# A change to a kernel

A Trainium2 kernel in Tile for eight cores. Each change is traced through the code before it is run; then its result is given, and at the end why.

## The inputs

From the reference program:

~~~python
D_MODEL = 1024
BATCH = 1
SEQ = 512
DEPTH = 1
DEC_BATCH = 1
DEC_SEQ = 512
PAST_LEN = 128
PLE_DIM = 256
M_HEADS = 4
M_QK = 128
M_V = 256
M_CHUNK = 64
M_CONV = 5
A_HEADS = 8
A_NOPE = 128
A_ROPE = 64
A_V = 128
Q_LORA = 256
KV_LORA = 256
ROPE_THETA = 10000.0
Q_BLOCK = 128
D_FF = -(-(8 * D_MODEL) // (3 * 256)) * 256
EPS = 1e-6
M_QK_W = 2 * M_HEADS * M_QK
M_V_W = M_HEADS * M_V
M_GATE_W = 4 * M_HEADS
MERGE_W = 2 * D_MODEL
IN_SIZES = (M_QK_W, M_V_W, M_V_W, M_GATE_W, Q_LORA, KV_LORA, A_ROPE, MERGE_W)
IN_W = M_QK_W + 2 * M_V_W + M_GATE_W + Q_LORA + KV_LORA + A_ROPE + MERGE_W
kernel_name = "hybrid_mlstm_mla_encoder"
_drawn_inputs = setup_float32
def setup_float32(seed: int = 0) -> dict:
    key = jax.random.key(0)
    ks = jax.random.split(key, 32)
    def nrm(k, shape, scale):
        return jax.random.normal(k, shape, jnp.float32) * scale
    def gain(k, shape):
        return 1.0 + 0.05 * jax.random.normal(k, shape, jnp.float32)
    i_bias = nrm(ks[10], (DEPTH, 2 * M_HEADS), 0.1)
    f_bias = 3.0 + nrm(ks[11], (DEPTH, 2 * M_HEADS), 0.5)
    return {
        "x_prompt": nrm(ks[0], (BATCH, SEQ, D_MODEL), 1.0),
        "x_sample": nrm(ks[1], (DEC_BATCH, DEC_SEQ, D_MODEL), 1.0),
        "p_prompt": nrm(ks[2], (DEPTH, BATCH, SEQ, PLE_DIM), 1.0),
        "p_sample": nrm(ks[3], (DEPTH, DEC_BATCH, DEC_SEQ, PLE_DIM), 1.0),
        "g_mix": gain(ks[4], (DEPTH, D_MODEL)),
        "w_in": nrm(ks[5], (DEPTH, D_MODEL, IN_W), D_MODEL ** -0.5),
        "b_gate": jnp.concatenate([i_bias, f_bias], axis=-1),
        "conv_w": nrm(ks[6], (DEPTH, M_CONV, M_QK_W), M_CONV ** -0.5),
        "g_mhead": gain(ks[7], (DEPTH, M_V_W)),
        "w_mo": nrm(ks[8], (DEPTH, M_V_W, D_MODEL), M_V_W ** -0.5),
        "g_q": gain(ks[9], (DEPTH, Q_LORA)),
        "w_uq": nrm(ks[12], (DEPTH, Q_LORA, A_HEADS * (A_NOPE + A_ROPE)), Q_LORA ** -0.5),
        "g_kv": gain(ks[13], (DEPTH, KV_LORA)),
        "w_ukv": nrm(ks[14], (DEPTH, KV_LORA, A_HEADS * (A_NOPE + A_V)), KV_LORA ** -0.5),
        "w_ao": nrm(ks[15], (DEPTH, A_HEADS * A_V, D_MODEL), (A_HEADS * A_V) ** -0.5),
        "w_out": nrm(ks[16], (DEPTH, D_MODEL, D_MODEL), D_MODEL ** -0.5),
        "g_ffn": gain(ks[17], (DEPTH, D_MODEL)),
        "w_gate": nrm(ks[18], (DEPTH, D_MODEL, D_FF), D_MODEL ** -0.5),
        "w_up": nrm(ks[19], (DEPTH, D_MODEL, D_FF), D_MODEL ** -0.5),
        "w_down": nrm(ks[20], (DEPTH, D_FF, D_MODEL), D_FF ** -0.5),
        "w_ple": nrm(ks[21], (DEPTH, PLE_DIM, D_MODEL), PLE_DIM ** -0.5),
        "w_ple_gate": nrm(ks[22], (DEPTH, D_MODEL, D_MODEL), D_MODEL ** -0.5),
        "g_final": gain(ks[23], (D_MODEL,)),
    }
def setup_float32(seed=0):
    import zlib
    import numpy as np
    out = dict(_drawn_inputs(seed))
    spreads = {}
    factors = {'g_mhead': 17.293, 'g_q': 8.0, 'g_kv': 8.0, 'g_ffn': 6.006}
    for name, (base, spread) in spreads.items():
        noise = np.random.default_rng([zlib.crc32(name.encode()), seed]).standard_normal(out[name].shape)
        drawn = base * np.exp(spread * noise) if base else spread * noise
        out[name] = __import__('jax').numpy.asarray(drawn.astype(out[name].dtype))
    for name, factor in factors.items():
        out[name] = (out[name] * factor).astype(out[name].dtype)
    return out
def setup_inputs():
    return {k: jnp.asarray(v).astype(jnp.bfloat16) for k, v in setup_float32(0).items()}
~~~

## The kernel

This version passes the check below. Parts that the changes do not touch are left out, as marked.

~~~python
import math
import numpy as np
import concourse.bass as bass
from concourse import mybir
from concourse.libnrt import PhysicalAddress, get_dma_mask_from_physical, logical_to_physical_core_id
bf = mybir.dt.bfloat16
f16 = mybir.dt.float16
f32 = mybir.dt.float32
ALU = mybir.AluOpType
AF = mybir.ActivationFunctionType
AX = mybir.AxisListType
RG = [list(range(8))]
OQK, OV, OO, OG, OCQ, OKR, OGM = 0, 1024, 2048, 3072, 3088, 3600, 3664
LNC = math.log(0.25 * 128 ** -0.5)
SCALE = 192 ** -0.5
BIG = 1.0e4
NW = (5, 6, 2)
NSQ = 704
FIN = [[(1,), (2, 3), (4, 5), (6, 7)], [(1,), (2, 3), (4, 5), (6, 7)]]
def input_shard_spec():
    tok = ("core_a", "core_b", "hbm")
    grp = ("core_b", "hbm")
    return {
        "p_prompt": (None, None, tok, None),
        "p_sample": (None, None, tok, None),
        "w_uq": (None, None, grp),
        "w_ukv": (None, None, grp),
        "g_mhead": (None, grp),
    }
# ... lines 30 to 56 left out
def kernel(tc, ins, outs):
    nc = tc.nc
    V, S, G, T = nc.vector, nc.scalar, nc.gpsimd, nc.tensor
# ... lines 60 to 62 left out
    w_in = ins["w_in"][0].rearrange("(c p) n -> p c n", p=128)
    bl = lambda b: slice(b * 128, b * 128 + 128)
    def rows(n):
        return ins[n][0].rearrange("(c p) n -> p c n", p=128)
    with tc.tile_pool(name="keep", bufs=1) as kp, \
         tc.tile_pool(name="wtsa", bufs=1) as wpa, \
         tc.tile_pool(name="psum", bufs=1, space=bass.MemoryType.PSUM) as pp:
        def ps_a(shape, dt=f32):
            return pp.tile(shape, dt, name="pa", tag="pa", bufs=2)
        def ps_m(shape, dt=f32):
            return pp.tile(shape, dt, name="pm", tag="pm", bufs=2)
        def ps_f(shape, dt=f32):
            return pp.tile(shape, dt, name="pf", tag="pf", bufs=2)
        def tr_ps(shape, dt=f16):
            return pp.tile(shape, dt, name="tr", tag="tr", bufs=2)
        halfs = kp.tile([128, 8], f32, name="halfs")
        V.memset(halfs[:], -0.5)
        zer = kp.tile([128, 1], f16, name="zer")
        V.memset(zer[:], 0.0)
        lnc = kp.tile([128, 1], f32, name="lnc")
        V.memset(lnc[:], LNC)
        def rstd(out, ss, n, mul, eps):
            V.tensor_scalar(out, ss, mul, eps, ALU.mult, ALU.add)
            G.tensor_tensor(out=out, in0=out, in1=halfs[:, 0:n], op=ALU.pow)
        asp2 = tc.tile_pool(name="stA2", bufs=1, side="right")
        ap = asp2.__enter__()
        asp1 = tc.tile_pool(name="stA1", bufs=1, side="right")
        a1 = asp1.__enter__()
        asp0 = tc.tile_pool(name="stA0", bufs=1)
        a0 = asp0.__enter__()
        S.preload_act_table_set("natural_log_exp_and_others")
        x = a0.tile([128, 4, 1024], bf, name="x")
# ... lines 95 to 100 left out
        tri = kp.tile([128, 4, 128], f16, name="tri")
        S.dma_start(out=tri[:, 3], in_=tri_d[:, 384:512])
        gx = kp.tile([8, 128], bf, name="gx")
        S.dma_start(out=gx[:], in_=ins["g_mix"][0].rearrange("(c p) -> c p", p=128))
        vr = ap.tile([14, 128], bf, name="vr")
        vr2 = ap.tile([18, 128], bf, name="vr2")
        bg = ap.tile([128, 16], bf, name="bg")
        sel = ap.tile([128, 6], f32, name="sel")
        rk = ap.tile([128, 2, 128], f16, name="rk")
        rp = a0.tile([128, 2, 512], f16, name="rp")
        mk = ap.tile([128, 256], f16, name="mk")
        maskf, maskb = mk[:, 0:128], mk[:, 128:256]
        po = kp.tile([128, 256], bf, name="po")
        xo = kp.tile([128, 1024], bf, name="xo")
        wpl = kp.tile([128, 2, 1024], bf, name="wpl")
        wv = a0.tile([128, 8, 272], bf, name="wv")
        nc.sync.dma_start(out=wv[:, :, 0:256], in_=w_in[:, :, bass.ds(grp * 256 + OV, 256)])
        nc.sync.dma_start(out=wv[:, :, 256:272], in_=w_in[:, :, OG:OG + 16])
        wc = a0.tile([128, 8, 320], bf, name="wc")
        for i in range(2):
            nc.sync.dma_start(out=wc[:, 4 * i:4 * i + 4], in_=w_in[:, 4 * i:4 * i + 4, bass.ds((grp // 2) * 256 + OCQ, 320)])
        wqk = a0.tile([128, 2, 8, 128], bf, name="wqk")
# ... lines 123 to 129 left out
        wuq = ap.tile([128, 2, 384], bf, name="wuq")
        wukv = ap.tile([128, 2, 512], bf, name="wukv")
        nc.sync.dma_start(out=wuq[:], in_=ins["w_uq"][0].rearrange("(c p) n -> p c n", p=128))
        nc.sync.dma_start(out=wukv[:], in_=ins["w_ukv"][0].rearrange("(c p) n -> p c n", p=128))
        wo = a1.tile([128, 8, 256], bf, name="wo")
# ... lines 135 to 139 left out
        wgm = a1.tile([128, 2, 8, 256], bf, name="wgm")
        idb = kp.tile([128, 128], bf, name="idb")
# ... lines 142 to 146 left out
        def release(n=99):
            while parked and n:
                n -= 1
                dst, src, first = parked.pop(0)
                G.tensor_copy(dst[0:1, 0, 0:1], first)
                nc.sync.dma_start(out=dst, in_=src)
        def wtile(src, first=None, park=2):
# ... lines 154 to 159 left out
            t = wpool[j].tile([128, 8, 512], bf, name="wt", tag="wt", bufs=NW[j])
# ... lines 161 to 173 left out
        o_send = kp.tile([128, 8, 2, 64], f16, name="o_send")
        o_recv = kp.tile([128, 8, 2, 64], f16, name="o_recv")
        h_send = kp.tile([128, 8, 2, 64], f16, name="h_send")
        h_recv = kp.tile([128, 8, 2, 64], f16, name="h_recv")
        g_send = kp.tile([128, 8, 4, 64], f16, name="g_send")
        g_recv = kp.tile([128, 8, 4, 64], f16, name="g_recv")
        c_send = ap.tile([128, 3, 256], f16, name="c_send")
        c_all = a0.tile([128, 4, 3, 256], f16, name="c_all")
# ... lines 182 to 184 left out
        def a2a(out, in_, sem, then=lambda: None):
            inc = cc.remote_dma_broadcast_einops(out[:].rearrange("p r h t -> p r (h t)"), in_[:].rearrange("p s h t -> p s (h t)"),
                                                 remote_sem=sem, rearrange="R P S F -> S P R F")
            then()
            cc.wait_inc(sem, inc, acquire=[out[:]])
        order = tc.manual_schedule(engines={mybir.EngineType.PE, mybir.EngineType.DVE, mybir.EngineType.Activation, mybir.EngineType.Pool, mybir.EngineType.SP})
        order.__enter__()
        wmt = kp.tile([128, 128], f16, name="wmt")
        V.memset(wmt[:], 0.0)
        wps = ps_m([128, 128])
        def warm(n):
            for _ in range(n):
                T.matmul(wps[:], lhsT=wmt[:], rhs=wmt[:], start=True, stop=True)
        warm(28)
        G.dma_start(out=sel[:], in_=sel_d[bass.ds(grp * 128, 128), :])
        G.dma_start(out=rk[:], in_=rk_d[bass.ds((pid % 2) * 256, 256), :].rearrange("(b p) f -> p b f", b=2))
        G.dma_start(out=bg[:], in_=ins["b_gate"][0:1, :].to_broadcast([128, 16]))
        V.tensor_copy(idb[:], tri[:, 3])
        gmixv = kp.tile([128, 8], f32, name="gmixv")
        gx_ps = ps_m([128, 8], bf)
        T.transpose(gx_ps[:], gx[:], idb[0:8, 0:8])
        hT = a1.tile([128, 8, 512], f16, name="hT")
        ssx = [ap.tile([128, 2], f32, name=f"ssx{b}") for b in range(4)]
        rsx = [ap.tile([128, 1], f32, name=f"rsx{b}") for b in range(4)]
        dgx = [a0.tile([128, 128], f16, name=f"dgx{b}") for b in range(4)]
        v1 = ap.tile([128, 4, 256], f16, name="v1")
        gt = ap.tile([128, 4, 16], f32, name="gt")
        pvs, tps = {}, {}
        def square(b):
            sq = a0.tile([128, 1024], bf, name="sq")
            S.activation(out=sq[:, 0:NSQ], in_=x[:, b, 0:NSQ], func=AF.Square, scale=1.0 / 32, accum_out=ssx[b][:, 0:1])
        def square2(b):
            sq = a0.tile([128, 1024 - NSQ], bf, name="sqv")
            V.scalar_tensor_tensor(out=sq[:], in0=x[:, b, NSQ:], scalar=1.0 / 1024, in1=x[:, b, NSQ:], op0=ALU.mult, op1=ALU.mult, accum_out=ssx[b][:, 1:2])
        def rs(b):
            V.tensor_scalar(rsx[b][:], ssx[b][:, 0:1], ssx[b][:, 1:2], 1e-6, ALU.add, ALU.add)
            G.tensor_tensor(out=rsx[b][:], in0=rsx[b][:], in1=halfs[:, 0:1], op=ALU.pow)
        def diag(b, E=V):
            E.tensor_scalar(dgx[b][:], idh, rsx[b][:], 1.0, ALU.mult, ALU.mult)
        def trans(b):
            tps[b] = tr_ps([128, 4, 128], f32), (ps_a if b % 2 else ps_f)([128, 4, 128])
            for c in range(8):
                T.matmul(tps[b][c // 4][:, c % 4], lhsT=x[:, b, c * 128:c * 128 + 128], rhs=dgx[b][:], start=True, stop=True)
        def evac(b, i, act=False):
            if act:
                for c in range(4):
                    S.activation(out=hT[:, 4 * i + c, bl(b)], in_=tps[b][i][:, c], func=AF.Copy, scale=gmixv[:, 4 * i + c:4 * i + c + 1])
            else:
                V.tensor_tensor(out=hT[:, 4 * i:4 * i + 4, bl(b)], in0=tps[b][i][:], in1=gmixv[:, 4 * i:4 * i + 4].unsqueeze(2).to_broadcast([128, 4, 128]), op=ALU.mult)
        def vproj(b):
            pvs[b] = ps_m([128, 272])
            for k in range(8):
                T.matmul(pvs[b][:], lhsT=hT[:, k, bl(b)], rhs=wv[:, k], start=k == 0, stop=k == 7)
        def vevac(b):
            V.tensor_tensor(out=gt[:, b], in0=pvs[b][:, 256:272], in1=bg[:], op=ALU.add)
            S.copy(out=v1[:, b], in_=pvs[b][:, 0:256])
        for b in range(4):
            square(b)
        square2(0)
        rs(0)
        V.tensor_copy(gmixv[:], gx_ps[:])
        square2(1)
        diag(0)
        trans(0)
        rs(1)
        diag(1, G)
        warm(8)
        trans(1)
        square2(2)
        evac(0, 0)
        rs(2)
        diag(2, G)
        warm(6)
        trans(2)
        square2(3)
        rs(3)
        diag(3, G)
        evac(0, 1)
        evac(1, 1, True)
        evac(1, 0)
        warm(4)
        trans(3)
        vproj(0)
        evac(2, 0)
        evac(2, 1, True)
        evac(3, 0)
        evac(3, 1, True)
        vproj(1)
        vevac(0)
        vevac(1)
        uu = ap.tile([128, 2, 516], f16, name="uu")
        G.memset(uu[:, :, 0:2], 0.0)
        G.memset(uu[:, :, 514:516], 0.0)
        qr = ap.tile([128, 2, 512], f16, name="qr")
        G.memset(qr[:], 0.0)
        G.dma_start(out=vr[10:12], in_=ins["g_q"][0].rearrange("(c p) -> c p", p=128))
        G.dma_start(out=vr[12:14], in_=ins["g_kv"][0].rearrange("(c p) -> c p", p=128))
        G.dma_start(out=vr2[0:8], in_=ins["g_ffn"][0].rearrange("(c p) -> c p", p=128))
        G.dma_start(out=vr2[8:10], in_=ins["g_mhead"][0].rearrange("(c p) -> c p", p=128))
        G.dma_start(out=vr2[10:18], in_=ins["g_final"][:].rearrange("(c p) -> c p", p=128))
        vt = kp.tile([128, 32], f32, name="vt")
        vt_ps = tr_ps([128, 32], bf)
        cw, gffn, gmh, gfin = vt[:, 0:10], vt[:, 14:22], vt[:, 22:24], vt[:, 24:32]
        dg = a1.tile([128, 10, 128], bf, name="dg")
        def diags(r):
            for j in r:
                V.tensor_scalar(dg[:, j], idb[:], cw[:, j:j + 1], None, ALU.mult)
        ssc = ap.tile([128, 2], f32, name="ssc")
        rsc = ap.tile([128, 2], f32, name="rsc")
        pc = [ps_a([128, 320]), ps_f([128, 320])]
        for k in range(8):
            for i in range(2):
                T.matmul(pc[i][:], lhsT=hT[:, k, bass.ds((pid % 2) * 256 + 128 * i, 128)], rhs=wc[:, k], start=k == 0, stop=k == 7)
        for i in range(2):
            sq = ap.tile([128, 256], bf, name="sqh", bufs=2)
            S.activation(out=sq[:], in_=pc[i][:, 0:256], func=AF.Square, accum_out=ssc[:, i:i + 1])
        rstd(rsc[:], ssc[:], 2, 1.0 / 256, 1e-6)
        kt = ap.tile([128, 2, 2, 64], f32, name="kt")
        cn = ap.tile([128, 2, 384], f16, name="cn")
        halves = lambda t: t.rearrange("p (h f) -> p h f", h=2)
        for i in range(2):
            kr = pc[i][:, 256:320]
            V.tensor_tensor(out=kt[:, i, 0], in0=kr, in1=rk[:, i, 0:64], op=ALU.mult)
            V.tensor_tensor(out=halves(kt[:, i, 1]), in0=halves(kr)[:, ::-1], in1=halves(rk[:, i, 64:128]), op=ALU.mult)
        for i in range(2):
            V.tensor_tensor(out=cn[:, i, 256:384].rearrange("p (d f) -> p d f", d=2), in0=kt[:, i, 0].unsqueeze(1).to_broadcast([128, 2, 64]),
                            in1=kt[:, i, 1].unsqueeze(1).to_broadcast([128, 2, 64]), op=ALU.add)
        vproj(2)
        V.tensor_scalar(cn[:, 0, 0:256], pc[0][:, 0:256], rsc[:, 0:1], None, ALU.mult)
        S.activation(out=cn[:, 1, 0:256], in_=pc[1][:, 0:256], func=AF.Copy, scale=rsc[:, 1:2])
        vevac(2)
        vproj(3)
        T.transpose(vt_ps[:, 0:14], vr[:], idb[0:14, 0:14])
        T.transpose(vt_ps[:, 14:32], vr2[:], idb[0:18, 0:18])
        V.tensor_copy(vt[:], vt_ps[:])
        gc = kp.tile([128, 3], f32, name="gc")
        V.memset(gc[:, 2:3], 1.0)
        V.tensor_scalar(gc[:, 0:2], vt[:, 10:12], sel[:, 4:5], SCALE, ALU.mult, ALU.mult)
        V.scalar_tensor_tensor(out=gc[:, 0:2], in0=vt[:, 12:14], scalar=sel[:, 5:6], in1=gc[:, 0:2], op0=ALU.mult, op1=ALU.add)
        tp = tr_ps([128, 2, 3, 128])
        for i in range(2):
            for c in range(3):
                T.transpose(tp[:, i, c], cn[:, i, bl(c)], idh)
        vevac(3)
        lf = gt[:, :, 8:16]
        e1 = ap.tile([128, 4, 8], f32, name="e1")
        V.scalar_tensor_tensor(out=e1[:], in0=lf, scalar=-1.0, in1=lf, op0=ALU.mult, op1=ALU.max)
        S.activation(out=e1[:], in_=e1[:], func=AF.Exp, scale=-1.0)
        S.activation(out=e1[:], in_=e1[:], func=AF.Ln, bias=1.0)
        S.preload_act_table_set("exp_and_others")
        for i in range(2):
            V.tensor_tensor(out=c_send[:, :, bl(i)], in0=tp[:, i], in1=gc[:].unsqueeze(2).to_broadcast([128, 3, 128]), op=ALU.mult)
        def qkproj(i):
            ps = ps_f([128, 512])
            for k in range(8):
                T.matmul(ps[:], lhsT=wqk[:, i, k], rhs=hT[:, k], start=k == 0, stop=k == 7)
            S.copy(out=uu[:, i, 2:514], in_=ps[:])
        qkproj(0)
        qkproj(1)
        order.__exit__(None, None, None)
        for arm in tc.SwitchCoreId([mybir.EngineType.Pool]):
            me = arm.logical % 8
            for i in range(1, 4):
                to = me // 4 * 4 + (me + i) % 4
                dst = logical_to_physical_core_id(arm.logical - me + to, arm.node_id_4, trn_type="TRN2")
                pa = PhysicalAddress.from_phys(dst, node_id=arm.node_id_4)
                mask = get_dma_mask_from_physical(arm.pa.phys, dst)
                cc.remote_dma(c_all[:, me % 4], c_send[:], remote_sem=c_sem, pid=pa.pnc, routing_id=pa.rid, dma_engine_mask=mask)
        order = tc.manual_schedule(engines={mybir.EngineType.PE, mybir.EngineType.DVE, mybir.EngineType.Activation, mybir.EngineType.Pool, mybir.EngineType.SP})
        order.__enter__()
        V.tensor_copy(c_all[:, bass.ds(grp, 1)], c_send[:].unsqueeze(1))
        cc.wait_inc(c_sem, 48, acquire=[c_all[:]])
        held = c_send[0:1, 0, 0:1]
        G.tensor_copy(wgm[0:1, 0, 0, 0:1], held)
        nc.sync.dma_start(out=wgm[:, 0], in_=w_in[:, :, bass.ds(grp * 256 + OGM, 256)])
        nc.sync.dma_start(out=wgm[:, 1], in_=w_in[:, :, bass.ds(grp * 256 + (OGM + 1024), 256)])
        pre = []
        for wn, n in (("w_ao", 0), ("w_ao", 1), ("w_mo", 0), ("w_mo", 1), ("w_out", 0)):
            pre.append(wtile(rows(wn)[:, :, n * 512:n * 512 + 512], held))
        ahead.extend(pre)
        wukv4 = wukv[:].rearrange("p c (h t f) -> p c h t f", h=2, t=2)
        wuq4 = wuq[:].rearrange("p c (h f) -> p c h f", h=2)
        wqr = ap.tile([128, 2, 2, 2, 64], bf, name="wqr")
        G.tensor_copy(wqr[:, 0], wuq4[:, :, :, 128:192])
        for i in range(2):
            G.tensor_copy(wqr[:, 1, :, :, 32 * i:32 * i + 32], wuq4[:, :, :, 160 - 32 * i:192 - 32 * i])
        qk = ap.tile([128, 2, 512], f16, name="qk")
        def conv_mm(i):
            pcv = ps_f([128, 512])
            for j in range(5):
                T.matmul(pcv[:], lhsT=dg[:, 5 * i + j], rhs=uu[:, i, j:j + 512], start=j == 0, stop=j == 4)
            th = ap.tile([128, 512], f16, name="th", tag="t512", bufs=2)
            S.activation(out=th[:], in_=pcv[:], func=AF.Tanh, scale=0.5)
            return pcv, th
        def conv_ev(i, pt):
            V.scalar_tensor_tensor(out=qk[:, i], in0=pt[1][:], scalar=1.0, in1=pt[0][:], op0=ALU.add, op1=ALU.mult)
        V.scalar_tensor_tensor(out=lf, in0=lf, scalar=0.0, in1=e1[:], op0=ALU.min, op1=ALU.subtract)
        g4 = ap.tile([128, 4, 4, 4], f32, name="g4")
        gsel = ap.tile([128, 4, 4], f32, name="gsel")
        V.tensor_tensor(out=g4[:].rearrange("p b x h -> p (b x) h"), in0=gt[:].rearrange("p b (x h) -> p (b x) h", h=4),
                        in1=sel[:, 0:4].unsqueeze(1).to_broadcast([128, 16, 4]), op=ALU.mult)
        V.tensor_reduce(out=gsel[:].rearrange("p b x -> p (b x)"), in_=g4[:].rearrange("p b x h -> p (b x) h"), axis=AX.X, op=ALU.add)
        lfh = ap.tile([128, 2, 2, 4], f16, name="lfh")
        lfs = gsel[:, :, 2:4].rearrange("p b d -> p d b")
        V.tensor_copy(lfh[:, 0], lfs)
        V.tensor_tensor(out=lfh[:, 1], in0=lfs, in1=lfh[:, 0], op=ALU.subtract)
        diags(range(10))
        Fps = ps_m([128, 2, 4])
        for d in range(2):
            for i in range(2):
                T.matmul(Fps[:, d], lhsT=(trib if d else trif), rhs=lfh[:, i, d], start=i == 0, stop=False, skip_group_check=True)
            for n in (1, 2, 3):
                for i in range(2):
                    o, r = (slice(n, 4), slice(0, 4 - n)) if d == 0 else (slice(0, 4 - n), slice(n, 4))
                    T.matmul(Fps[:, d, o], lhsT=onesc, rhs=lfh[:, i, d, r], start=False, stop=n == 3 and i == 1, skip_group_check=True)
        Fc = ap.tile([128, 2, 4], f32, name="Fc")
        ccol = ap.tile([128, 2, 4], f32, name="ccol")
        cbc = ap.tile([128, 2, 4], f32, name="cbc")
        V.tensor_copy(Fc[:], Fps[:])
        V.tensor_tensor(out=ccol[:], in0=gsel[:, :, 0:2].rearrange("p b d -> p d b"), in1=Fc[:], op=ALU.subtract)
        chl = ap.tile([128, 2, 2, 4], f16, name="chl")
        V.tensor_copy(chl[:, 0], ccol[:])
        V.tensor_tensor(out=chl[:, 1], in0=ccol[:], in1=chl[:, 0], op=ALU.subtract)
        V.tensor_scalar(cbc[:], ccol[:], LNC, None, ALU.add)
        blk4 = lambda t: t.unsqueeze(1).to_broadcast([128, 4, 128])
        kms = []
        for d in range(2):
            km = ap.tile([128, 4, 128], f32, name="km", bufs=2)
            G.tensor_tensor(out=km[:], in0=blk4(trif if d == 0 else trib), in1=ccol[:, d].unsqueeze(2).to_broadcast([128, 4, 128]), op=ALU.mult)
            G.tensor_tensor(out=km[:], in0=km[:], in1=blk4(maskb if d else maskf), op=ALU.subtract)
            kms.append(km)
        c_of = lambda k0, k: c_all[:, k0:k0 + 2, k]
        krT = ap.tile([128, 4, 128], f16, name="krT")
        MM = [ap.tile([128, 512], f32, name=f"M{d}") for d in range(2)]
        def scan(d):
            cb = ps_m([128, 512])
            for b in range(4):
                for i in range(2):
                    T.matmul(cb[:, bl(b)], lhsT=chl[:, i, d, b:b + 1].to_broadcast([128, 128]), rhs=idh, start=i == 0, stop=i == 1)
            rv = (lambda t: t[:, ::-1]) if d else (lambda t: t[:, :])
            V.tensor_tensor_scan(out=rv(MM[d]), data0=zer[:].to_broadcast([128, 512]), data1=rv(cb), initial=0.0, op0=ALU.add, op1=ALU.max)
        emn = ap.tile([128, 4, 2], f32, name="emn")
        em = ap.tile([128, 2, 4], f32, name="em")
        ejs = []
        def dist():
            for d in range(2):
                mt = ap.tile([128, 4, 128], f32, name="mt", bufs=2)
                G.tensor_tensor(out=mt[:], in0=MM[d][:].rearrange("p (b t) -> p b t", b=4), in1=blk4(trib if d else trif), op=ALU.mult)
                G.tensor_tensor(out=kms[d][:], in0=mt[:], in1=kms[d][:], op=ALU.subtract)
            for d in range(2):
                ej = ap.tile([128, 4, 128], f32, name="mt", bufs=2)
                G.tensor_tensor(out=ej[:], in0=MM[d][:].rearrange("p (b t) -> p b t", b=4), in1=blk4(idh), op=ALU.mult)
                ejs.append(ej)
        o1 = ap.tile([128, 4, 256], f16, name="o1")
        def ogate(b):
            ps = ps_f([128, 256])
            for k in range(8):
                T.matmul(ps[:], lhsT=hT[:, k, bl(b)], rhs=wo[:, k], start=k == 0, stop=k == 7)
            yield
            S.activation(out=o1[:, b], in_=ps[:], func=AF.Tanh, scale=0.5)
            G.tensor_scalar(o1[:, b], o1[:, b], 1.0, 1.0, ALU.add, ALU.mult)
        def mgate(m):
            ps = ps_f([128, 512])
            for k in range(8):
                T.matmul(ps[:], lhsT=wgm[:, m // 2, k, bl(m % 2)], rhs=hT[:, k], start=k == 0, stop=k == 7)
                if k == 3:
                    yield
            yield
            S.activation(out=g_send[:, :, m], in_=ps[:].rearrange("p (s t) -> p s t", s=8), func=AF.Tanh, scale=0.5)
        fills = []
        def start_fill(gen):
            fills.append(gen)
        def fill(n=1):
            for _ in range(n):
                while fills:
                    try:
                        next(fills[0])
                        break
                    except StopIteration:
                        fills.pop(0)
        qn = ap.tile([128, 2, 512], f16, name="qn")
        kn = ap.tile([128, 2, 512], f16, name="kn")
        va = ap.tile([128, 4, 256], f16, name="va")
        Wd = [ap.tile([128, 4, 512], f16, name=f"W{d}") for d in range(2)]
        def wrange(d, j):
            return (0, 128 * j) if d else (128 * j + 128, 512)
        def woff(d):
            for j in range(4):
                lo, hi = wrange(d, j)
                if hi > lo:
                    S.activation(out=Wd[d][:, j, lo:hi], in_=MM[d][:, lo:hi], func=AF.Exp, scale=-1.0, bias=cbc[:, d, j:j + 1])
        def wdiag(d):
            w = Wd[d][:]
            diag = bass.AP(w.tensor, w.offset, [w.ap[0], [640, 4], [1, 128]])
            S.activation(out=diag, in_=kms[d][:], func=AF.Exp, scale=-1.0, bias=lnc[:])
        def proj2(ps_, w, dst, E, k0):
            ps = ps_([128, 512])
            for k in range(2):
                T.matmul(ps[:], lhsT=w(k), rhs=c_of(k0, k), start=k == 0, stop=k == 1)
            (E.copy if E is S else E.tensor_copy)(out=dst, in_=ps[:])
        pT = [ap.tile([128, 4, 512], f16, name="pT", tag="pT", bufs=2) for _ in range(2)]
        sps, prs, nms, tpp, pps = {}, {}, {}, {}, {}
        def att_s(i):
            h, b = i // 4, i % 4
            ps = sps[i] = ps_a([128, 512])
            T.matmul(ps[:], lhsT=qn[:, h, bl(b)], rhs=kn[:, h], start=True, stop=False)
            T.matmul(ps[:], lhsT=qr[:, h, bl(b)], rhs=krT[:], start=False, stop=True)
        def att_e(i):
            att_r(i)
            att_x(i)
        def att_r(i):
            nm = nms[i] = ap.tile([128, 3], f32, name="nm", bufs=4)
            V.reduce_max(out=nm[:, 0:1], in_=sps[i][:], axis=AX.X, negate=True)
        def att_x(i):
            nm = nms[i]
            pr = prs[i] = ap.tile([128, 512], f16, name="pr", bufs=4)
            S.activation(out=pr[:], in_=sps[i][:], func=AF.Exp, bias=nm[:, 0:1], accum_out=nm[:, 1:2])
        def att_n(i):
            V.reciprocal(nms[i][:, 2:3], nms[i][:, 1:2])
            dr = ap.tile([128, 128], f16, name="dr", bufs=3)
            V.tensor_scalar(dr[:], idh, nms[i][:, 2:3], None, ALU.mult)
            nms[i] = dr
        def att_t(i):
            tp = tpp[i] = tr_ps([128, 4, 128], f32)
            for c in range(4):
                T.matmul(tp[:, c], lhsT=prs[i][:, bl(c)], rhs=nms[i][:], start=True, stop=True)
        def att_p(i, E=None):
            if E is V:
                V.tensor_copy(pT[i // 4][:, :, bl(i % 4)], tpp[i][:])
            else:
                S.copy(out=pT[i // 4][:, :, bl(i % 4)], in_=tpp[i][:])
        def pv_mm(h):
            ps = sps["o"] = ps_a([128, 512])
            for c in range(4):
                T.matmul(ps[:], lhsT=va[:, c, h * 128:h * 128 + 128], rhs=pT[h][:, c], start=c == 0, stop=c == 3)
        def pv_ev(h):
            V.tensor_copy(o_send[:, :, h], sps["o"][:].rearrange("p (s t) -> p s t", s=8))
        def pmat(j):
            pps[j] = ps_m([128, 512])
            T.matmul(pps[j][:], lhsT=qk[:, 1, bl(j)], rhs=qk[:, 0], start=True, stop=True)
        def pmul(d, j):
            lo, hi = (0, 128 * j + 128) if d else (128 * j, 512)
            P = Wd[d][:, j, lo:hi]
            V.tensor_tensor(out=P, in0=pps[j][:, lo:hi], in1=P, op=ALU.mult)
        dab = ap.tile([128, 4, 2], f32, name="dab")
        rc = ap.tile([128, 4, 2], f32, name="rc")
        nps, hms, hhs = {}, {}, {}
        def den_mm():
            dn = nps["d"] = ps_m([128, 4, 2])
            for b in range(4):
                for d in range(2):
                    js = range(b, 4) if d else range(0, b + 1)
                    for j in js:
                        T.matmul(dn[:, b, d:d + 1], lhsT=Wd[d][:, j, bl(b)], rhs=onesc[:, 0:1], start=j == js[0], stop=j == js[-1])
        def den_ev():
            dn = nps["d"]
            V.tensor_scalar(rc[:], dn[:], -1.0, None, ALU.mult)
            V.tensor_tensor(out=dab[:], in0=rc[:], in1=dn[:], op=ALU.max)
            V.tensor_tensor(out=dab[:], in0=dab[:], in1=emn[:], op=ALU.max)
            V.reciprocal(rc[:], dab[:])
        def num(b):
            ps = nps[b] = ps_m([128, 2, 256])
            for d in range(2):
                js = range(b, 4) if d else range(0, b + 1)
                for j in js:
                    T.matmul(ps[:, d], lhsT=Wd[d][:, j, bl(b)], rhs=v1[:, j], start=j == js[0], stop=j == js[-1])
        def h_f(b):
            hms[b] = [ap.tile([128, 256], f32, name="hf", bufs=2), ap.tile([128, 256], f32, name="hm", bufs=3)]
            S.activation(out=hms[b][0][:], in_=nps[b][:, 0], func=AF.Copy, scale=rc[:, b, 0:1])
        def h_m(b):
            hf, hm = hms[b]
            V.scalar_tensor_tensor(out=hm[:], in0=nps[b][:, 1], scalar=rc[:, b, 1:2], in1=hf[:], op0=ALU.mult, op1=ALU.add)
        def h_q(b):
            ss = hhs[b] = ap.tile([128, 2], f32, name="ssh", bufs=4)
            sq = ap.tile([128, 256], bf, name="sqh", bufs=2)
            S.activation(out=sq[:], in_=hms[b][1][:], func=AF.Square, accum_out=ss[:, 0:1])
        def h_r(b):
            ss = hhs[b]
            rstd(ss[:, 1:2], ss[:, 0:1], 1, 4.0 / 256, 4e-6)
        def h_h(b):
            hh = hms[b] + [ap.tile([128, 256], f16, name="hh", bufs=2)]
            V.scalar_tensor_tensor(out=hh[2][:], in0=hh[1][:], scalar=hhs[b][:, 1:2], in1=o1[:, b], op0=ALU.mult, op1=ALU.mult)
            hms[b] = hh
        def h_t(b):
            tp = tr_ps([128, 2, 128])
            for c in range(2):
                T.transpose(tp[:, c], hms[b][2][:, bl(c)], idh)
            hhs[b] = tp
        def h_s(b):
            for c in range(2):
                V.tensor_scalar(h_send[:, 2 * b:2 * b + 2, c], hhs[b][:, c].rearrange("p (s t) -> p s t", s=2), gmh[:, c:c + 1], None, ALU.mult)
        for b in range(4):
            start_fill(ogate(b))
        for m in range(4):
            start_fill(mgate(m))
        qt = []
        for i in range(2):
            ps = (ps_f if i else ps_a)([128, 512])
            for k in range(2):
                T.matmul(ps[:], lhsT=wqr[:, i, k].rearrange("p a b -> p (a b)"), rhs=c_of(0, k), start=k == 0, stop=k == 1)
            t = ap.tile([128, 512], f16, name="qt", tag="t512", bufs=2)
            V.tensor_tensor(out=t[:], in0=ps[:], in1=rp[:, i], op=ALU.mult)
            qt.append(t)
        V.tensor_copy(krT[:].rearrange("p (a b) t -> p a (b t)", a=2), c_of(2, 2))
        for i in range(2):
            V.tensor_tensor(out=qr[64 * i:64 * i + 64, i], in0=qt[0][64 * i:64 * i + 64], in1=qt[1][64 * i:64 * i + 64], op=ALU.add)
        proj2(ps_a, lambda k: wuq4[:, k, 0, 0:128], qn[:, 0], S, 0)
        proj2(ps_f, lambda k: wukv4[:, k, 0, 0], kn[:, 0], S, 2)
        scan(0)
        def va_part(i, ps_):
            ps = ps_([128, 2, 2, 128])
            for b in range(2):
                for k in range(2):
                    T.matmul(ps[:, b], lhsT=c_all[:, 2 + i, k, bl(b)], rhs=wukv4[:, k, :, 1], start=k == 0, stop=k == 1)
            S.copy(out=va[:, 2 * i:2 * i + 2], in_=ps[:].rearrange("p b h f -> p b (h f)"))
        def slot(i, t, acts=lambda: None, E=None):
            att_n(i - 1)
            if i == 3:
                V.tensor_reduce(out=em[:, 0], in_=ejs[0][:], axis=AX.X, op=ALU.add)
            att_t(t)
            if i < 8:
                att_s(i)
                att_r(i)
            att_p(t, E)
            acts()
            if i < 8:
                att_x(i)
        va_part(0, ps_f)
        att_s(0)
        att_e(0)
        scan(1)
        dist()
        va_part(1, ps_f)
        att_s(1)
        att_e(1)
        pc0 = conv_mm(0)
        att_n(0)
        pc1 = conv_mm(1)
        conv_ev(0, pc0)
        slot(2, 0, lambda: woff(0))
        conv_ev(1, pc1)
        tr32 = lambda shape: tr_ps(shape, f32)
        proj2(tr32, lambda k: wuq4[:, k, 1, 0:128], qn[:, 1], S, 0)
        proj2(tr32, lambda k: wukv4[:, k, 1, 0], kn[:, 1], V, 2)
        asp0.__exit__(None, None, None)
        wsp2 = tc.tile_pool(name="wtsb", bufs=1, reuse_waits="tile")
        wpool.append(wsp2.__enter__())
        ahead.append(wtile(rows("w_out")[:, :, 512:1024], False))
        ahead.extend([wtile(rows(n)[:, :, 0:512], False) for n in ("w_gate", "w_up")])
        ahead.append(wtile(rows("w_gate")[:, :, 512:1024], False))
        fill()
        pmat(0)
        slot(3, 1, lambda: wdiag(0), V)
        pmat(1)
        pmul(0, 0)
        fill()
        slot(4, 2, lambda: woff(1), V)
        pmul(0, 1)
        fill()
        slot(5, 3, lambda: wdiag(1))
        pmul(1, 0)
        pmul(1, 1)
        fill()
        pmat(2)
        pv_mm(0)
        pmul(0, 2)
        pmul(1, 2)
        pv_ev(0)
        pmat(3)
        slot(6, 4)
        pmul(0, 3)
        pmul(1, 3)
        V.tensor_reduce(out=em[:, 1], in_=ejs[1][:], axis=AX.X, op=ALU.add)
        V.tensor_tensor(out=em[:], in0=em[:], in1=Fc[:], op=ALU.add)
        V.tensor_scalar(em[:], em[:], -80.0, None, ALU.max)
        S.activation(out=emn[:].rearrange("p b d -> p d b"), in_=em[:], func=AF.Exp, scale=-1.0)
        fill()
        slot(7, 5)
        den_mm()
        num(0)
        den_ev()
        h_f(0)
        fill()
        slot(8, 6)
        h_m(0)
        h_q(0)
        num(1)
        h_f(1)
        fill()
        h_r(0)
        h_m(1)
        h_q(1)
        num(2)
        att_t(7)
        att_p(7)
        h_f(2)
        h_h(0)
        h_r(1)
        fill()
        h_t(0)
        h_m(2)
        h_q(2)
        num(3)
        h_f(3)
        h_s(0)
        h_h(1)
        h_r(2)
        pv_mm(1)
        pv_ev(1)
        oh, hh_, gh = o_send[0:1, 0, 0, 0:1], h_send[0:1, 0, 0, 0:1], g_send[0:1, 0, 3, 0:1]
        ahead.append(wtile(rows("w_up")[:, :, 512:1024], [None, None, oh, oh]))
        a2a(o_recv, o_send, o_sem, release)
        h_t(1)
        h_m(3)
        h_q(3)
        fill()
        h_s(1)
        h_h(2)
# ... lines 703 to 718 left out
        wsp3 = tc.tile_pool(name="wtsc", bufs=1, side="right", reuse_waits="tile")
        wpool.append(wsp3.__enter__())
        ahead.append(wtile(rows("w_up")[:, :, 1024:1536], False))
        lsp = tc.tile_pool(name="late", bufs=1, side="right", reuse_waits="tile")
        lp = lsp.__enter__()
        HALF = [slice(0, 64), slice(64, 128)]
        def proj(wn, rhs, sink):
            w = [wtile(rows(wn)[:, :, n * 512:n * 512 + 512]) for n in range(2)]
            for a in range(2):
                ps = (ps_f if a else ps_a)([128, 8, 64])
                for m in range(8):
                    for k in range(8):
                        T.matmul(ps[:, m], lhsT=w[m // 4][:, k, bl(m % 4)], rhs=rhs(k, a), start=k == 0, stop=k == 7)
                sink(a, ps)
        mg = lp.tile([128, 8, 128], f16, name="mg", tag="mgx4")
        ma = lp.tile([128, 8, 128], f16, name="ma", tag="maxg")
        gv = g_recv[:].rearrange("p (a g) (i c) t -> p i a g c t", a=2, i=2)
        def chunk(recv, kc, a):
            return recv[:, 4 * a + kc // 2, kc % 2]
        def gated(dst, i):
            def sink(a, ps):
                V.scalar_tensor_tensor(out=dst[:, :, HALF[a]].rearrange("p (g c) t -> p g c t", c=2), in0=gv[:, i, a], scalar=1.0,
                                       in1=ps[:].rearrange("p (g c) t -> p g c t", c=2), op0=ALU.add, op1=ALU.mult)
                if i == 0:
                    V.tensor_tensor(out=mg[:, :, HALF[a]], in0=mg[:, :, HALF[a]], in1=ma[:, :, HALF[a]], op=ALU.add)
            return sink
        xT = lp.tile([128, 8, 128], f32, name="xT")
        tp = tr_ps([128, 8, 128], bf)
        for c in range(8):
            T.transpose(tp[:, c], xo[:, bl(c)], idb[:])
        V.tensor_copy(xT[:], tp[:])
        proj("w_ao", lambda k, a: chunk(o_recv, k, a), gated(ma, 1))
        proj("w_mo", lambda k, a: chunk(h_recv, k, a), gated(mg, 0))
        x2 = lp.tile([128, 8, 128], f32, name="x2")
        h2 = lp.tile([128, 8, 128], f16, name="h2")
        sq2 = lp.tile([128, 8, 128], f16, name="sq2")
        def sink_x2(a, ps):
            sl = HALF[a]
            V.scalar_tensor_tensor(out=x2[:, :, sl], in0=ps[:], scalar=0.5, in1=xT[:, :, sl], op0=ALU.mult, op1=ALU.add)
            V.tensor_tensor(out=h2[:, :, sl], in0=x2[:, :, sl], in1=gffn.unsqueeze(2).to_broadcast([128, 8, 64]), op=ALU.mult)
            S.activation(out=sq2[:, :, sl], in_=x2[:, :, sl], func=AF.Square, scale=1.0 / 32)
        proj("w_out", lambda k, a: mg[:, k, HALF[a]], sink_x2)
        r2 = lp.tile([128, 1], f32, name="r2")
        r2d = lp.tile([128, 2, 128], f16, name="r2d")
        r2f = lp.tile([128, 128], f32, name="r2f")
        rb = lp.tile([128, 128], f32, name="rb")
        def rstd2a():
            sp_ = tr_ps([128, 1], f32)
            for k in range(8):
                T.matmul(sp_[:], lhsT=sq2[:, k], rhs=tri[:, 2, 0:1], start=k == 0, stop=k == 7)
            rstd(r2[:], sp_[:], 1, 1.0, 1e-6)
            V.tensor_scalar(r2f[:], idh, r2[:], None, ALU.mult)
            V.tensor_copy(r2d[:, 0], r2f[:])
            V.tensor_tensor(out=r2d[:, 1], in0=r2f[:], in1=r2d[:, 0], op=ALU.subtract)
        def rstd2b():
            bp = tr_ps([128, 128], f32)
            for i in range(2):
                T.matmul(bp[:], lhsT=onesc, rhs=r2d[:, i], start=i == 0, stop=i == 1)
            V.tensor_copy(rb[:], bp[:])
        pTo = lp.tile([128, 2, 128], bf, name="pTo")
        pl = lp.tile([128, 8, 128], f16, name="pl")
        def ple_tr():
            tp = tr_ps([128, 2, 128], bf)
            for c in range(2):
                T.transpose(tp[:, c], po[:, bl(c)], idb[:])
            V.tensor_copy(pTo[:], tp[:])
        def ple_proj():
            for n in range(2):
                ps = ps_f([128, 4, 128])
                for m in range(4):
                    for k in range(2):
                        T.matmul(ps[:, m], lhsT=wpl[:, k, bl(4 * n + m)], rhs=pTo[:, k], start=k == 0, stop=k == 1)
                S.activation(out=pl[:, 4 * n:4 * n + 4], in_=ps[:], func=AF.Copy, scale=0.5)
        ff = lp.tile([128, 22, 128], f16, name="ff")
        xg = lp.tile([128, 8, 128], f16, name="xg", tag="maxg")
        for n in range(6):
# ... lines 795 to 797 left out
            wu = wtile(rows("w_up")[:, :, n * 512:n * 512 + wd])
            pg, pu = ps_a([128, 4, 128]), ps_m([128, 4, 128])
            for a, sl in enumerate(HALF if n == 0 else [slice(0, 128)]):
                for w, ps in ((wg, pg), (wu, pu)):
                    for m in range(nm_):
                        for k in range(8):
                            T.matmul(ps[:, m, sl], lhsT=w[:, k, bl(m)], rhs=h2[:, k, sl], start=k == 0, stop=k == 7)
                if n == 0:
                    (rstd2b if a else rstd2a)()
            if n == 1:
                ple_tr()
            if n == 2:
                ple_proj()
            rbb = rb[:].unsqueeze(1).to_broadcast([128, nm_, 128])
            gg = lp.tile([128, 4, 128], f16, name="gg", bufs=2)
            tg = lp.tile([128, 4, 128], f16, name="tg", bufs=2)
            ug = lp.tile([128, 4, 128], f16, name="ug", bufs=2)
# ... lines 815 to 822 left out
        x3 = lp.tile([128, 8, 128], f16, name="x3")
        zt = lp.tile([128, 8, 128], f16, name="zt")
        x4 = lp.tile([128, 8, 128], f16, name="x4", tag="mgx4")
        sq4 = lp.tile([128, 8, 128], f16, name="sq4")
        tg4 = lp.tile([128, 8, 128], f16, name="tg4")
        s4 = lp.tile([64, 2, 2], f32, name="s4")
        ys = [lp.tile([64, 1024], bf, name=f"y{a}") for a in range(2)]
        fin = [[lp.tile([64, len(rs), 1024], bf, name=f"fin{a}{q}") for q, rs in enumerate(FIN[a])] for a in range(2)]
        bank = lambda n: slice(4 * n, 4 * n + 4)
        def down(a, pd, n, ks, outer=False, ms=range(4)):
            mk_ = [(m, k) for k in ks for m in ms] if outer else [(m, k) for m in ms for k in ks]
            for m, k in mk_:
                T.matmul(pd[n][:, m], lhsT=wd[k // 4][:, k % 4, bl(4 * n + m)], rhs=ff[:, k, HALF[a]],
                         start=k == 0 and (m == 0 or not outer), stop=k == 21, skip_group_check=True)
        def down_ev(a, pd, n):
            V.scalar_tensor_tensor(out=x3[:, bank(n), HALF[a]], in0=pd[n][:], scalar=0.5, in1=x2[:, bank(n), HALF[a]], op0=ALU.mult, op1=ALU.add)
        def gate(a, pz, kh, ms):
            for m, out in ms:
                for k in range(4 * kh, 4 * kh + 4):
                    T.matmul(out, lhsT=wl[kh][:, k % 4, bl(m)], rhs=x3[:, k, HALF[a]],
                             start=k == 0 and m in pz, stop=k == 7, skip_group_check=True)
        def zts(a):
            V.tensor_tensor(out=zt[:, :, HALF[a]], in0=x3[:, :, HALF[a]], in1=pl[:, :, HALF[a]], op=ALU.add)
        def ple(a, pz, cuts):
            sls = [(slice(None), slice(lo, hi), HALF[a]) for lo, hi in cuts]
            def gain(lo, hi):
                V.tensor_tensor(out=xg[:, lo:hi, HALF[a]], in0=x4[:, lo:hi, HALF[a]], in1=gfin[:, lo:hi].unsqueeze(2).to_broadcast([128, hi - lo, 64]), op=ALU.mult)
            for p, sl in zip(pz, sls):
                S.activation(out=tg4[sl], in_=p, func=AF.Tanh, scale=0.5)
# ... lines 852 to 859 left out
        def token(a, tps, sp_):
            for c in range(8):
                T.matmul(sp_[:], lhsT=sq4[:, c, HALF[a]], rhs=tri[:, 2, 0:1], start=c == 0, stop=c == 7)
            for c in range(8):
                T.transpose(tps[c > 2][:, c - 3 * (c > 2)], xg[:, c, HALF[a]], idh)
        def finish(a, sp_):
            V.tensor_scalar(s4[:, a, 0:1], sp_[:], 1.0, 1e-6, ALU.mult, ALU.add)
            G.tensor_tensor(out=s4[:, a, 1:2], in0=s4[:, a, 0:1], in1=halfs[0:64, 0:1], op=ALU.pow)
        def scale(a, tps):
            S.activation(out=ys[a][:, 0:384], in_=tps[0][:].rearrange("p a b -> p (a b)"), func=AF.Copy, scale=s4[:, a, 1:2])
            V.tensor_scalar(ys[a][:, 384:1024], tps[1][:].rearrange("p a b -> p (a b)"), s4[:, a, 1:2], None, ALU.mult)
        with tc.collective(replica_groups=RG, shared_outs=[f[:] for fs in fin for f in fs], sems=sum(len(f) for f in FIN)) as fc:
            sems = [fc.sems[:len(FIN[0])], fc.sems[len(FIN[0]):]]
            def send(a):
                for arm in tc.SwitchCoreId([mybir.EngineType.Pool]):
                    me = arm.logical % 8
                    dst = logical_to_physical_core_id(arm.logical - me, arm.node_id_4, trn_type="TRN2")
                    pa = PhysicalAddress.from_phys(dst, node_id=arm.node_id_4)
                    if me == 0:
                        fc.wait_entry_barrier(synchronizes=[fin[a][0][:]])
                        continue
                    (q,) = [i for i, rs in enumerate(FIN[a]) if me in rs]
                    fc.remote_dma(fin[a][q][:, me - FIN[a][q][0]], ys[a][:], remote_sem=sems[a][q], pid=pa.pnc, routing_id=pa.rid,
                                  dma_engine_mask=get_dma_mask_from_physical(arm.pa.phys, dst))
            with tc.manual_schedule(engines={mybir.EngineType.PE, mybir.EngineType.DVE, mybir.EngineType.Activation, mybir.EngineType.Pool}):
                pd = [ps_f([128, 4, 64]) for _ in range(2)]
                for k in range(16):
                    for n in range(2):
                        down(0, pd, n, [k], True)
                for n in range(2):
                    down(0, pd, n, range(16, 22), True)
                    down_ev(0, pd, n)
                pd = [ps_f([128, 4, 64]) for _ in range(2)]
                down(1, pd, 0, range(22))
                zts(0)
# ... lines 895 to 901 left out
                ple(0, [p[:] for p in pz], [(0, 4), (4, 8)])
                sp_ = ps_m([64, 1])
                tps = [tr_ps([64, n, 128]) for n in (3, 5)]
                down(1, pd, 1, range(22), ms=(3,))
# ... lines 906 to 909 left out
                scale(0, tps)
                pz = [ps_a([128, 4, 64]), ps_a([128, 2, 64]), ps_f([128, 2, 64])]
                outm = [(m, pz[0][:, m] if m < 4 else pz[m // 2 - 1][:, m % 2]) for m in range(8)]
                for n in range(2):
# ... lines 914 to 916 left out
            with tc.manual_schedule(engines={mybir.EngineType.PE, mybir.EngineType.DVE, mybir.EngineType.Activation, mybir.EngineType.Pool}):
                ple(1, [p[:] for p in pz], [(0, 4), (4, 6), (6, 8)])
                sp_ = ps_m([64, 1])
                tps = [tr_ps([64, n, 128]) for n in (3, 5)]
                token(1, tps, sp_)
# ... lines 922 to 934 left out
~~~

## The check

Each version is built for the chip and then run in the instruction-level simulator with its race detector on. The run must end, and the outputs must be finite and agree with the reference within bounds. A version can fail by a data race, a semaphore race, a deadlock, NaN or inf, wrong values, a read of memory that it has not written, or a refusal by the build. The simulator fills memory that was never written with NaN and refuses most reads of bytes that still belong to an earlier tile. Tile gives a tile its slot at its first write; tiles of one tag take their slots in the order in which the code first writes them, while other ready work may be reordered; a deadlock over slots is found when the kernel is built.

## Change 1, to the kernel above

~~~diff
--- before.py
+++ after.py
@@ -312,8 +312,6 @@
         vproj(2)
         V.tensor_scalar(cn[:, 0, 0:256], pc[0][:, 0:256], rsc[:, 0:1], None, ALU.mult)
         S.activation(out=cn[:, 1, 0:256], in_=pc[1][:, 0:256], func=AF.Copy, scale=rsc[:, 1:2])
-        vevac(2)
-        vproj(3)
         T.transpose(vt_ps[:, 0:14], vr[:], idb[0:14, 0:14])
         T.transpose(vt_ps[:, 14:32], vr2[:], idb[0:18, 0:18])
         V.tensor_copy(vt[:], vt_ps[:])
@@ -321,10 +319,14 @@
         V.memset(gc[:, 2:3], 1.0)
         V.tensor_scalar(gc[:, 0:2], vt[:, 10:12], sel[:, 4:5], SCALE, ALU.mult, ALU.mult)
         V.scalar_tensor_tensor(out=gc[:, 0:2], in0=vt[:, 12:14], scalar=sel[:, 5:6], in1=gc[:, 0:2], op0=ALU.mult, op1=ALU.add)
+        vevac(2)
+        vproj(3)
         tp = tr_ps([128, 2, 3, 128])
         for i in range(2):
             for c in range(3):
                 T.transpose(tp[:, i, c], cn[:, i, bl(c)], idh)
+        for i in range(2):
+            V.tensor_tensor(out=c_send[:, :, bl(i)], in0=tp[:, i], in1=gc[:].unsqueeze(2).to_broadcast([128, 3, 128]), op=ALU.mult)
         vevac(3)
         lf = gt[:, :, 8:16]
         e1 = ap.tile([128, 4, 8], f32, name="e1")
@@ -332,8 +334,6 @@
         S.activation(out=e1[:], in_=e1[:], func=AF.Exp, scale=-1.0)
         S.activation(out=e1[:], in_=e1[:], func=AF.Ln, bias=1.0)
         S.preload_act_table_set("exp_and_others")
-        for i in range(2):
-            V.tensor_tensor(out=c_send[:, :, bl(i)], in0=tp[:, i], in1=gc[:].unsqueeze(2).to_broadcast([128, 3, 128]), op=ALU.mult)
         def qkproj(i):
             ps = ps_f([128, 512])
             for k in range(8):
@@ -369,11 +369,11 @@
         for i in range(2):
             G.tensor_copy(wqr[:, 1, :, :, 32 * i:32 * i + 32], wuq4[:, :, :, 160 - 32 * i:192 - 32 * i])
         qk = ap.tile([128, 2, 512], f16, name="qk")
-        def conv_mm(i):
-            pcv = ps_f([128, 512])
+        def conv_mm(i, ps_=ps_f):
+            pcv = ps_([128, 512])
             for j in range(5):
                 T.matmul(pcv[:], lhsT=dg[:, 5 * i + j], rhs=uu[:, i, j:j + 512], start=j == 0, stop=j == 4)
-            th = ap.tile([128, 512], f16, name="th", tag="t512", bufs=2)
+            th = ap.tile([128, 512], f16, name=f"th{i}")
             S.activation(out=th[:], in_=pcv[:], func=AF.Tanh, scale=0.5)
             return pcv, th
         def conv_ev(i, pt):
@@ -577,6 +577,7 @@
             start_fill(ogate(b))
         for m in range(4):
             start_fill(mgate(m))
+        pc0 = conv_mm(0, ps_m)
         qt = []
         for i in range(2):
             ps = (ps_f if i else ps_a)([128, 512])
@@ -588,6 +589,7 @@
         V.tensor_copy(krT[:].rearrange("p (a b) t -> p a (b t)", a=2), c_of(2, 2))
         for i in range(2):
             V.tensor_tensor(out=qr[64 * i:64 * i + 64, i], in0=qt[0][64 * i:64 * i + 64], in1=qt[1][64 * i:64 * i + 64], op=ALU.add)
+        conv_ev(0, pc0)
         proj2(ps_a, lambda k: wuq4[:, k, 0, 0:128], qn[:, 0], S, 0)
         proj2(ps_f, lambda k: wukv4[:, k, 0, 0], kn[:, 0], S, 2)
         scan(0)
@@ -617,10 +619,8 @@
         va_part(1, ps_f)
         att_s(1)
         att_e(1)
-        pc0 = conv_mm(0)
         att_n(0)
         pc1 = conv_mm(1)
-        conv_ev(0, pc0)
         slot(2, 0, lambda: woff(0))
         conv_ev(1, pc1)
         tr32 = lambda shape: tr_ps(shape, f32)
~~~

### Trace

1. The hunks, in order.
 - `vevac(2)` and `vproj(3)` move below the `vt_ps` transposes and the `gc` lines (tags pm and tr; `gt`, `v1`).
 - The two `c_send` multiplies move from after the activation-table preload to before `vevac(3)`.
 - `conv_mm` gains a `ps_` argument. Its `th` leaves tag t512 for tiles `th0` and `th1` in `ap`.
 - `conv_mm(0, ps_m)` runs before the `qt` loop (pf becomes pm), and `conv_ev(0, pc0)` runs after the `qr` adds. The old calls after `att_e(1)` go.

2. Does the moved `vproj(3)` find a slot? The pm tiles in first-write order are `wps`, `gx_ps`, `pvs[0]`, `pvs[1]`, `pvs[2]`, `pvs[3]`. `pvs[3]` needs only `vevac(1)`, far above. The PE order is vproj(2), vt transposes, vproj(3), six `tp` transposes. On tr, `vt_ps` follows `tps[2][0]` and `tp` follows `tps[3][0]`, both evacuated by `evac(2, 0)` and `evac(3, 0)`. No slot waits on later work.

3. Could the engine orders form a cycle here? DVE runs `cn[:, 0]`, the `vt` copy, `gc`, vevac(2), the two `c_send` multiplies, vevac(3). The `vt` copy waits for the two transposes, which precede vproj(3) on PE. The multiplies wait for `tp`, hence for vproj(3) and for `cn`, whose second block ACT writes before the `v1[:, 2]` copy. Nothing on PE waits for a `c_send` multiply before `tp` completes. The graph is acyclic.

4. Are the operands of `c_send` complete? `gc[:, 2:3]` is set to 1.0 and `gc[:, 0:2]` is written by both DVE operations above. `tp` is 2*3*128*2 = 1536 bytes, one bank, and is the only PSUM input. The Trainium skill asks for a wait even on a same-engine read-after-write; Tile generates it from the tile accesses. `lf` is read after vevac(3), so `gt` is full. The remote sends still follow the writes of `c_send`.

5. Does the earlier `conv_mm(0, ps_m)` have its inputs? It reads `dg[:, 0..4]` and `uu[:, 0, j:j + 512]`. `diags(range(10))` is on DVE before the `Fps` copy. `qkproj(0)` fills columns 2 to 513 and Pool memsets fill 0:2 and 514:516. At j=4 the read covers 4 to 515, inside 516. All writers precede it.

6. Slots around it: pm goes on with Fps, pc0, `cb` of scan(0), `cb` of scan(1), pmat(0). scan(0) needs `V.tensor_copy(Fc[:], Fps[:])`, already issued. scan(1) needs `conv_ev(0, pc0)`, which DVE has before the first scan. pf becomes qt1, kn, va0, va1, conv1, ogate(0). conv1 waits for va0's ACT copy and ogate(0) for va1's; both precede. pa loses nothing. No hold across a later request.

7. Would t512 have trapped it? Had `th` stayed, th0, qt0, qt1 in two slots would make qt1 wait for `conv_ev(0)`, which DVE reaches only after qt1. The new names avoid this: t512 holds just the two `qt` tiles, and th0 and th1 have separate storage. Even sharing one slot, th1 would wait only for the earlier `conv_ev(0)`.

8. Does the extra 2 * 1024 bytes fit? The tight moment is after `wtsb` opens with `ap` and `a1` still live.
 - keep, padded to 32: 25120.
 - wtsa 5 * 8192 = 40960; wtsb 6 * 8192 = 49152.
 - stA1: 4096 + 8192 + 8192 + 2560 = 23040.
 - stA2 before: up to `cn` 17056, up to `chl` 22784, up to `va` 44352, with Wd and pT 60736, up to `rc` 65792, with hf, hm, ssh, hh 72064. After: 74112.
 
 The sum is 212384, against the Trainium skill's 224 - 16, about 208 KiB. A few hundred bytes remain. Left-out lines could hold a tile, but every printed tile name used is declared in print except the constants, which look like slices of `tri`. Before `wtsb`, the a0 pool of 33664 replaces 49152, so that moment is looser.

9. Values: `conv_ev(0)` writes `qk[:, 0]` from th0 and pc0, one PSUM input, after ACT's Tanh, under the preloaded exp set that the Trainium skill lists with tanh. pmat(0) reads `qk[:, 0]` and `qk[:, 1]` after both evacuations. The arithmetic is unchanged.

10. No ordering or slot fault emerged. The riskiest new access is pc0 in the pm ring, closed by `conv_ev(0, pc0)` standing before `scan(0)`. The remaining doubt is the margin of a few hundred bytes. The forecast is a pass.

Verdict before the run: it passes the check (chance of passing: 84 in 100).

### Result

The version passed the check.

## Why change 1 passed

A near version deadlocked:

~~~text
concourse.bass_interp.DeadlockException: Deadlock detected!
Tile qt_2127 (needed by I-2128, InstTensorTensor from kernel.py::587) is waiting for a slot of tag 't512' of pool 'stA2' (bufs=2); all of that tag's slots are held by qt_2122, th_2117.
If the tiles on a line above must be live at the same time, raise bufs= for their tag or give some of them another tag.
Core 0, ins I-2129, InstTensorCopy from kernel.py::589 deadlocked waiting for instruction I-2128, InstTensorTensor from kernel.py::587 to start in instruction I-2129
[cut]
~~~

From that version to this one:

~~~diff
--- before.py
+++ after.py
@@ -374,5 +374,5 @@
             for j in range(5):
                 T.matmul(pcv[:], lhsT=dg[:, 5 * i + j], rhs=uu[:, i, j:j + 512], start=j == 0, stop=j == 4)
-            th = ap.tile([128, 512], f16, name="th", tag="t512", bufs=2)
+            th = ap.tile([128, 512], f16, name=f"th{i}")
             S.activation(out=th[:], in_=pcv[:], func=AF.Tanh, scale=0.5)
             return pcv, th
~~~

The change moves `conv_mm(0, ps_m)` ahead of the `qt` loop, and `conv_ev(0, pc0)`, the last reader of its `th`, stays after the loop and the `qr` adds. DVE issues in code order under `tc.manual_schedule`, so anything the loop takes must be free without `conv_ev(0)`.

In the near version `th` still carried `tag="t512", bufs=2`. `th` took one slot, the first `qt` the other, and the second `qt` had none. The message says so: `qt_2127` waits, and `qt_2122` and `th_2117` hold the slots. `qt_2122` is read only by the `qr` adds, `th_2117` only by `conv_ev(0)`; both sit on DVE behind I-2128, the multiply that needs `qt_2127`. The `krT` copy, I-2129, is stuck behind it.

In this version `name=f"th{i}"` without the tag gives `th0` and `th1` storage of their own, so t512 holds only the two `qt` tiles. The rule comes from the message and the code order: the slots of a tag must not all be held until work queued behind its next requester.

Before the change `conv_mm(0)` came after the `qr` adds, which had freed both `qt` slots. The PSUM side holds too: the next pm tile to need pc0's slot is the second `scan`, after `conv_ev(0, pc0)`.

On a chip. No chip run of this version is shown, and a pass in the simulator leaves that open.

The trace in hindsight. The forecast was right. Step 7 decided it: it predicted that a tagged `th` makes `qt1` wait for `conv_ev(0)`, which the near run confirms. Steps 2 and 6 recount correctly for the order of the pm, pf and tr tiles. Step 8's sums recount to 212384 bytes and a margin of a few hundred bytes.

Step 8 is false in "every printed tile name used is declared in print except the constants": `wg`, `wl` and `wd` are also indexed as tiles without a printed declaration. They are used later than the moment summed. Step 8 also guessed that the constants "look like slices of `tri`", which rests on left-out lines. The pass settles that the build found room, though not the exact margin.

To carry over. When a producer in a manual schedule is moved ahead of other tiles of its tag, list who holds each slot and check that, where all slots are held, the last reader of some holder is queued before the next tile of that tag is written.
